# A change to a kernel

A Trainium2 kernel in raw Bass. Each change is traced through the code before it is run; then its result is given, and at the end why.

## The inputs

From the reference program:

~~~python
D_MODEL = 1024
BATCH = 1
SEQ = 512
DEPTH = 1
N_MIXERS = 3
HEAD_DIM = 64
N_HEADS = D_MODEL // HEAD_DIM
Q_DIM = N_HEADS * HEAD_DIM
Q_BLOCK = 128
ALIBI_MAX = 8.0
NORM_EPS = 1e-6
NEG_BIG = -1e30
FORCE_SCORE = 1e4
NSA_KV_HEADS = 4
NSA_GROUP = N_HEADS // NSA_KV_HEADS
NSA_KV_DIM = NSA_KV_HEADS * HEAD_DIM
CMP_BLOCK = 32
CMP_STRIDE = 16
CMP_HIDDEN = 256
SEL_BLOCK = 64
N_SELECT = 16
NSA_WINDOW = 512
NSA_IN = Q_DIM + 6 * NSA_KV_DIM + 3 * N_HEADS
SWA_KV_HEADS = 2
SWA_GROUP = N_HEADS // SWA_KV_HEADS
SWA_KV_DIM = SWA_KV_HEADS * HEAD_DIM
SWA_WINDOW = 128
SWA_IN = Q_DIM + 2 * SWA_KV_DIM
FOX_HEADS = N_HEADS
FOX_IN = 3 * Q_DIM + FOX_HEADS
D_FF = 2816
CONV_WIDTH = 3
N_NSA_LAYERS = (DEPTH - 0 + N_MIXERS - 1) // N_MIXERS
N_SWA_LAYERS = (DEPTH - 1 + N_MIXERS - 1) // N_MIXERS
N_FOX_LAYERS = (DEPTH - 2 + N_MIXERS - 1) // N_MIXERS
kernel_name = 'hybrid_nsa_swa_fox_convglu'
_drawn_inputs = setup_inputs
def setup_inputs(seed: int = 0) -> dict:
    key = jax.random.key(seed)
    k = jax.random.split(key, 20)
    def dense(kk, shape, fan_in):
        return jax.random.normal(kk, shape, jnp.float32) * fan_in ** -0.5
    def gain(kk, shape):
        return 1.0 + 0.05 * jax.random.normal(kk, shape, jnp.float32)
    return {
        'x': jax.random.normal(k[0], (BATCH, SEQ, D_MODEL), jnp.float32),
        'attn_norm': gain(k[1], (DEPTH, D_MODEL)),
        'mlp_norm': gain(k[2], (DEPTH, D_MODEL)),
        'final_norm': gain(k[3], (D_MODEL,)),
        'nsa_w_in': dense(k[4], (N_NSA_LAYERS, D_MODEL, NSA_IN), D_MODEL),
        'nsa_cmp_pos': 0.1 * jax.random.normal(k[5], (N_NSA_LAYERS, 2, CMP_BLOCK, HEAD_DIM), jnp.float32),
        'nsa_cmp_w1': dense(k[6], (N_NSA_LAYERS, 2, CMP_BLOCK * HEAD_DIM, CMP_HIDDEN), CMP_BLOCK * HEAD_DIM),
        'nsa_cmp_w2': dense(k[7], (N_NSA_LAYERS, 2, CMP_HIDDEN, HEAD_DIM), CMP_HIDDEN),
        'nsa_w_out': dense(k[8], (N_NSA_LAYERS, Q_DIM, D_MODEL), Q_DIM),
        'swa_w_in': dense(k[9], (N_SWA_LAYERS, D_MODEL, SWA_IN), D_MODEL),
        'swa_sinks': 0.5 * jax.random.normal(k[10], (N_SWA_LAYERS, N_HEADS), jnp.float32),
        'swa_w_out': dense(k[11], (N_SWA_LAYERS, Q_DIM, D_MODEL), Q_DIM),
        'fox_w_in': dense(k[12], (N_FOX_LAYERS, D_MODEL, FOX_IN), D_MODEL),
        'fox_f_bias': jax.random.uniform(k[13], (N_FOX_LAYERS, FOX_HEADS), jnp.float32, minval=2.0, maxval=5.0),
        'fox_w_out': dense(k[14], (N_FOX_LAYERS, Q_DIM, D_MODEL), Q_DIM),
        'mlp_w_up': dense(k[15], (DEPTH, D_MODEL, 2 * D_FF), D_MODEL),
        'mlp_conv_w': dense(k[16], (DEPTH, CONV_WIDTH, 2 * D_FF), CONV_WIDTH),
        'mlp_conv_b': 0.02 * jax.random.normal(k[17], (DEPTH, 2 * D_FF), jnp.float32),
        'mlp_w_down': dense(k[18], (DEPTH, D_FF, D_MODEL), D_FF),
    }
def setup_inputs(seed=0):
    import zlib
    import numpy as np
    out = dict(_drawn_inputs(seed))
    spreads = {}
    factors = {'mlp_conv_b': 4.121}
    for name, (base, spread) in spreads.items():
        noise = np.random.default_rng([zlib.crc32(name.encode()), seed]).standard_normal(out[name].shape)
        drawn = base * np.exp(spread * noise) if base else spread * noise
        out[name] = __import__('jax').numpy.asarray(drawn.astype(out[name].dtype))
    for name, factor in factors.items():
        out[name] = (out[name] * factor).astype(out[name].dtype)
    return out
~~~

## The kernel

This version passes the check below. Parts that the changes do not touch are left out, as marked.

~~~python
from contextlib import ExitStack
import concourse.bass as bass
from concourse import mybir
F32 = mybir.dt.float32
F32R = mybir.dt.float32r
ALU = mybir.AluOpType
ACT = mybir.ActivationFunctionType
AX = mybir.AxisListType.X
P = 128
T = 512
D = 1024
TB = T // P
KT = D // P
HD = 64
HEADS = D // HD
GROUPS = 4
R = HEADS // GROUPS
KV = GROUPS * HD
COL_KC, COL_VC, COL_KS, COL_VS, COL_KW, COL_VW, COL_GATE = (D + n * KV for n in range(7))
W_IN = COL_GATE + 3 * HEADS
COL_GATE_TILE = W_IN - P
GATE_ROW = P - 3 * HEADS
CMP, STRIDE = 32, 16
NC = T // STRIDE
TP = T + CMP // 2
CJ = CMP * HD // P
HID = 256
FF = 2816
FT = FF // P
EPS = 1e-6
SCALE = HD ** -0.5
MASKED = 1e32
GELU_C = 0.7978845608028654
SLOPE_STEP = 2.0 ** (-8.0 * R / HEADS)
RING = 4
N_GATE = 0
N_CMP = 1
N_FIRST = [N_CMP + GROUPS]
# ... lines 39 to 42 left out
N_GRP = N_CMP + GROUPS + 2 * CJ // RING
N_OUT = N_GRP + 4 * GROUPS
N_UP = N_OUT + KT
N_DOWN = N_UP + 2 * FT
N_END = N_DOWN + FT
UNITS = 2 * TB + 1
SCORE_UNITS = [[(0, 1)], [(0, 2)], [(0, 3)], [(0, 0), (1, 0)], [(1, 1)], [(1, 2)], [(1, 3)], 'compressed', None]
SCORED = len(SCORE_UNITS) - 1
U_WIN, U_CMP = 3, 7
STEPS = R * UNITS
AHEAD = 14
BEHIND = 3
W_HID = {-14: (0, 6), -13: (6, 9), -12: (9, 11), -11: (11, 13), -10: (13, 16)}
W_Q = {-9: (0, 2), -8: (2, 4), -7: (4, 6), -6: (6, 8)}
W_V = {-5: (0, 3), -4: (3, 6), -3: (6, 8)}
W_KC, W_GELU, W_GT = -13, -9, -5
TURN = BEHIND + 1
SC_RING, TR_RING, PT_RING = 2, 3, 4
PROJECT = [(4, 6), (12, 6), (22, 6), (30, 6)]
V_POS, V_CB = 0, 2 * CJ
V_A = V_CB + 2 * FT
V_CW = V_A
N_CONST = 11
def slot(n):
    return (n + 3) % RING
def slopes():
    return [2.0 ** (-8.0 * (r + 1) / HEADS) for r in range(R)]
def group_tile(G, i):
    return N_FIRST[i] if first_group(G) else N_GRP + i + RING * G
def first_group(G):
    return isinstance(G, int) and G == 0
def poff(i):
    return P * i * (i + 1) // 2
# ... lines 76 to 80 left out
def build(nc, x, attn_norm, mlp_norm, final_norm, nsa_w_in, cmp_pos, cmp_w1, cmp_w2, nsa_w_out, mlp_w_up, conv_w, conv_b, mlp_w_down, out):
    ctx = ExitStack()
    w_in, w_out, w_up, w_down = (w[0] for w in (nsa_w_in, nsa_w_out, mlp_w_up, mlp_w_down))
    with ctx:
# ... lines 85 to 96 left out
        def sem(name):
            return ctx.enter_context(nc.semaphore(name))
# ... lines 99 to 118 left out
        def region(specs, at=base):
            made = []
            for name, shape, dt in specs:
                t, at = sb(name, shape, dt, at=at)
                made.append(t)
            return made
# ... lines 125 to 129 left out
            ("gel", [P, 2, HID], F32), ("gel2", [P, 2, HID], F32),
            ("gTr", [P, GROUPS, 2, TB, NC], F32), ("w2d", [P, 2, 2, HD], F32), ("w2v", [P, 2, HD], F32),
            ("blk", [P, 2, CJ, GROUPS, NC], F32)], at=base + 3 * P * 4 + TB * D * 4)
        (qq, kk_h, kk_l, vv, vvc, prob, pt_h, pt_l, otmp, osum, oT_h, oT_l, sc_c, pbd, vT, mn, mn_c, sums, rs) = region([
            ("qq", [P, R, T], F32R), ("kk_h", [P, 2, T], F32R), ("kk_l", [P, 2, T], F32R),
            ("vv", [P, 2, TB, 2, HD], F32R), ("vvc", [P, 2, HD], F32R), ("prob", [P, 2, 2, poff(TB)], F32),
            ("pt_h", [P, PT_RING, T], F32R), ("pt_l", [P, PT_RING, T], F32R), ("otmp", [P, T], F32), ("osum", [P, 2, T], F32),
            ("oT_h", [P, KT, T], F32R), ("oT_l", [P, KT, T], F32R),
            ("sc_c", [P, 2, TB, NC], F32), ("pbd", [P, 2, TB, TB, NC], F32), ("vT", [P, T], F32),
            ("mn", [P, 2, 2 * TB], F32), ("mn_c", [P, 2, TB], F32), ("sums", [P, 2, 3, TB], F32), ("rs", [P, 2, 3, TB], F32)])
        aT_h, aT_l, conv, th, act, fgain, mgain = region([
            ("aT_h", [P, FT, T], F32R), ("aT_l", [P, FT, T], F32R),
            ("conv", [P, RING, T], F32), ("th", [P, 2, T], F32), ("act", [P, 2, T], F32), ("fgain", [P, D], F32), ("mgain", [P, D], F32)],
# ... lines 143 to 145 left out
        bank = [ctx.enter_context(nc.psum_tensor(f"bank{n}", [P, 512], F32)) for n in range(8)]
        pj = bank[0:2]
# ... lines 148 to 150 left out
        def kv_bank(G):
            return pj[1] if first_group(G) else pj[0]
# ... lines 153 to 157 left out
        again_in, mgain_in, fgain_in = sem("again_in"), sem("mgain_in"), sem("fgain_in")
# ... lines 159 to 161 left out
        wh_done, wl_done, tile_done = sem("wh_done"), sem("wl_done"), sem("tile_done")
        sq_done, mean_done, rstd_done, xn_done = sem("sq_done"), sem("mean_done"), sem("rstd_done"), sem("xn_done")
        vecT_ready, vec_done = sem("vecT_ready"), sem("vec_done")
        xT_ready, hT_h_done, hT_done = sem("xT_ready"), sem("hT_h_done"), sem("hT_done")
        pj_evac = sem("pj_evac")
        glT_done, gateT_ready, gate_tanh, gates_done = sem("glT_done"), sem("gateT_ready"), sem("gate_tanh"), sem("gates_done")
        c_copied = sem("c_copied")
        blks_done, blkh_done, blk_done = sem("blks_done"), sem("blkh_done"), sem("blk_done")
        gel_step, gel_tanh, gelT_ready, gT_done = sem("gel_step"), sem("gel_tanh"), sem("gelT_ready"), sem("gT_done")
        cmp_ready, kkch_done, cmp_done = sem("cmp_ready"), sem("kkch_done"), sem("cmp_done")
        bias_done, pbd_clear = sem("bias_done"), sem("pbd_clear")
        kvh_done, vT_done, gel_mid = sem("kvh_done"), sem("vT_done"), sem("gel_mid")
        vvc_done = sem("vvc_done")
        qh_done = sem("qh_done")
        scores_ready, masked, exp_done = sem("scores_ready"), sem("masked"), sem("exp_done")
        c_min, c_shifted, c_exp, c_sum = sem("c_min"), sem("c_shifted"), sem("c_exp"), sem("c_sum")
        recip_done, rs_done, p_scaled, diag_done = sem("recip_done"), sem("rs_done"), sem("p_scaled"), sem("diag_done")
# ... lines 179 to 186 left out
        C_MASKED = SC_RING
        C_TR = 2 * UNITS
        C_PT = TR_RING
        C_AV = PT_RING
        C_O = 2
        C_CONV = RING
        C_AH = 2
# ... lines 194 to 257 left out
        def _(pool):
# ... lines 259 to 289 left out
            def low(n, more=None):
                s = slot(n)
                pool.wait_ge(wh_done, n + 1 if more is None else n + 1 + RING * more)
                g.tensor_tensor(wl[:, s, :], raw[:, s, :], wh[:, s, :].bitcast(F32), ALU.subtract).then_inc(wl_done, 1)
            def scale(X, par, b):
                pool.wait_ge(rs_done, 3 * X + 1 + b)
                pool.sem_inc(scale_begun, 1)
                for i in range(TB):
                    p = prob[:, par, b, poff(i):poff(i) + (i + 1) * P]
                    g.tensor_scalar(p, p, rs[:, par, 1 + b, i:i + 1], 1.0, ALU.mult, ALU.mult).then_inc(p_scaled, 1)
            def scale_head(X, par):
                scale(X, par, 0)
                scale(X, par, 1)
            for t in range(TB):
                rms(0, t)
            low(N_GATE)
            for n in range(N_CMP, N_GRP + 2 * RING - 1):
                low(n)
            scale_head(0, 0)
            low(N_GRP + 2 * RING - 1)
            with pool.Fori(0, GROUPS - 1) as i:
                for r in range(R):
                    scale_head(R * i + r + 1, (r + 1) % 2)
                    low(N_GRP + 2 * RING + r, i)
            for r in range(R - 1):
                scale_head(R * (GROUPS - 1) + r + 1, (r + 1) % 2)
            for n in range(N_OUT + RING, N_UP):
                low(n)
            for t in range(TB):
                if t == TB - 1:
# ... lines 320 to 331 left out
        def _(act_):
            a = nc.scalar
            def high(n, more=None):
                s = slot(n)
                stream_wait(act_, n, more)
                if n >= RING:
                    act_.wait_ge(tile_done, n - RING + 1 if more is None else n - RING + 1 + RING * more)
                a.activation(wh[:, s, :], raw[:, s, :], ACT.Copy).then_inc(wh_done, 1)
# ... lines 340 to 348 left out
            for e in range(2):
                a.dma_start(w2d[:, :, e, :], cmp_w2[0, 0].rearrange("(h p) d -> p h d", p=P)).then_inc(w2_in, 16)
            a.dma_start(w2v[:, :, :], cmp_w2[0, 1].rearrange("(h p) d -> p h d", p=P)).then_inc(w2_in, 16)
            a.dma_start(mgain[:, :], mlp_norm.broadcast_to([P, D])).then_inc(mgain_in, 16)
            a.dma_start(fgain[:, :], final_norm.rearrange("(a d) -> a d", a=1).broadcast_to([P, D])).then_inc(fgain_in, 16)
            def square(which, t, junk):
                a.activation(junk, xs[:, t, :], ACT.Square, accum_out=sumsq[:, which, t:t + 1]).then_inc(sq_done, 1)
            def hT_high(which, t):
                for h in range(2):
                    act_.wait_ge(xT_ready, 2 * TB * which + 2 * t + h + 1)
                    a.activation(hT_h[:, 4 * h:4 * h + 4, t * P:(t + 1) * P], bank[2 * t + h][:, :].rearrange("p (k c) -> p k c", c=P), ACT.Copy)\
                        .then_inc(hT_h_done, 1)
# ... lines 361 to 391 left out
            def gelu_tanh(c):
                act_.wait_ge(gel_step, 4 * c + 3)
                a.activation(gel2[:, c, :], gel2[:, c, :], ACT.Tanh, scale=GELU_C).then_inc(gel_tanh, 1)
# ... lines 395 to 408 left out
            def pt_high(G, w):
                n = unit_cols(w)
                act_.wait_ge(tr_ready, STEPS * G + w + 1 + C_TR)
                act_.wait_ge(av_done, STEPS * G + w + 1)
                a.activation(pt_h[:, w % PT_RING, 0:n], tr[w % TR_RING][:, 0:n], ACT.Copy).then_inc(pth_done, 1)
            def o_copy(G, r):
                half = (r % 2) * HD
                act_.wait_ge(av_done, STEPS * G + UNITS * (r + 1) + C_AV)
                a.activation(otmp[half:half + HD, :], ob[r % 2][HD:P, :], ACT.Copy).then_inc(o_copied, 1)
            def o_high(G, r):
                half = (r % 2) * HD
                act_.wait_ge(o_summed, R * G + r + 1 + C_O)
                a.activation(oT_h[half:half + HD, bass.ds(2 * G + r // 2, 1), :], osum[half:half + HD, r % 2:r % 2 + 1, :], ACT.Copy)\
                    .then_inc(oh_done, 1)
            def q_high(G, q):
                act_.wait_ge(tile_done, group_tile(G, 2 * q) + 1)
                for e in range(2):
                    rows_ = slice(HD * e, HD * e + HD)
                    a.activation(qq[rows_, 2 * q + e, :], pj[0][rows_, :], ACT.Copy, scale=-SCALE).then_inc(qh_done, 1)
            def k_high(G, b):
                act_.wait_ge(tile_done, group_tile(G, 1) + 1)
                for half in (b, 1 - b):
                    a.activation(kk_h[HD * half:HD * half + HD, b, :], kv_bank(G)[HD * b:HD * b + HD, :], ACT.Copy).then_inc(kvh_done, 1)
            def v_copy(G):
                act_.wait_ge(tile_done, group_tile(G, 3) + 1)
                a.activation(vT[:, :], kv_bank(G)[:, :], ACT.Copy).then_inc(vT_done, 1)
            def v_high(G, b):
                act_.wait_ge(gateT_ready, G + 2)
                if b == 1:
                    act_.wait_ge(pj_evac, 6 * G + 5 + GROUPS)
                a.activation(vv[:, b, :, 0, :], kv_bank(G)[:, :].rearrange("p (t b d) -> p b t d", t=TB, b=2)[:, b, :, :], ACT.Copy).then_inc(kvh_done, 1)
            def steps(G, first, last, project_next):
                for w in range(first, last):
                    r, u = divmod(w, UNITS)
                    if w > BEHIND and u == BEHIND:
                        o_copy(G, r - 1)
                    if 0 <= w and (project_next or w < STEPS):
                        pt_high(G, w)
                    if 0 <= w + AHEAD - 1 and (project_next or w + AHEAD - 1 < STEPS):
                        exp_unit(G, w + AHEAD - 1)
                    if w > BEHIND and u == BEHIND:
                        o_high(G, r - 1)
                    for q in range(CJ // RING):
                        if w - 1 in W_HID and W_HID[w - 1][0] < RING * (q + 1) <= W_HID[w - 1][1]:
                            high(N_W1[1] + q + RING)
                    if w == W_KC + 1:
                        act_.wait_ge(cmp_ready, 1)
                        a.activation(kkc_h[:, :, :].rearrange("p g n -> p (g n)"), bank[6][:, 0:GROUPS * NC], ACT.Copy).then_inc(kkch_done, 1)
                    if w == W_GELU:
                        gelu_tanh(1)
                    if w == -5:
                        high(N_FIRST[2] + RING)
                        q_high(0, 1)
                    if w == -2:
                        v_copy(0)
                        high(N_FIRST[3] + RING)
                    if w in (-1, 0):
                        v_high(0, w + 1)
                    if not project_next:
                        continue
                    if w == 10:
                        act_.wait_ge(scores_ready, SCORED * (R * G + 2))
                        q_high(G + 1, 0)
                        high(N_GRP + 2 * RING, G)
                    if w == 18:
                        act_.wait_ge(scores_ready, SCORED * (R * G + 3) + U_WIN + 1)
                        k_high(G + 1, 0)
                        high(N_GRP + 2 * RING + 1, G)
                    if w == 20:
                        act_.wait_ge(scores_ready, SCORED * (R * G + 3) + U_CMP)
                        k_high(G + 1, 1)
                    if w == 28:
                        act_.wait_ge(scores_ready, SCORED * (R * G + 4))
                        q_high(G + 1, 1)
                        high(N_GRP + 2 * RING + 2, G)
                    if w == 36:
                        v_copy(G + 1)
                        high(N_GRP + 2 * RING + 3, G)
                    if w == 37:
                        act_.wait_ge(av_done, STEPS * G + STEPS - UNITS + TB + C_AV)
                        v_high(G + 1, 0)
                    if w == 38:
                        act_.wait_ge(av_done, STEPS * G + STEPS - 1 + C_AV)
                        v_high(G + 1, 1)
            high(N_FIRST[0] + RING)
            q_high(0, 0)
            for n in range(N_W1[0] + RING, N_W1[0] + RING + CJ // RING):
                high(n)
            gelu_tanh(0)
            high(N_FIRST[1] + RING)
            k_high(0, 0)
            k_high(0, 1)
            steps(0, -AHEAD, TURN, True)
            with act_.Fori(0, GROUPS - 1) as G:
                steps(G, TURN, STEPS + TURN, True)
            steps(GROUPS - 1, TURN, STEPS + TURN, False)
            for n in range(N_OUT + RING, N_UP):
                high(n)
            for t in range(TB):
                if t == TB - 1:
# ... lines 509 to 544 left out
        def _(dve):
# ... lines 546 to 608 left out
            def gelu(c):
                x_, y_ = gel[:, c, :], gel2[:, c, :]
                dve.wait_ge(tile_done, N_W1[c] + CJ // RING)
                v_.tensor_copy(x_, hid[c][:, 0:HID]).then_inc(gel_step, 1)
                dve.wait_ge(gel_step, 4 * c + 1)
                v_.tensor_tensor(y_, x_, x_, ALU.mult).then_inc(gel_step, 1)
                dve.wait_ge(gel_step, 4 * c + 2)
                v_.tensor_scalar(y_, y_, 0.044715, 1.0, ALU.mult, ALU.add).then_inc(gel_mid, 1)
                dve.wait_ge(gel_mid, 2 * c + 1)
                v_.tensor_tensor(y_, y_, x_, ALU.mult).then_inc(gel_step, 1)
            def gelu_end(c):
                x_, y_ = gel[:, c, :], gel2[:, c, :]
                dve.wait_ge(gel_tanh, c + 1)
                v_.tensor_scalar(y_, y_, 0.5, 0.5, ALU.mult, ALU.add).then_inc(gel_mid, 1)
                dve.wait_ge(gel_mid, 2 * c + 2)
                v_.tensor_tensor(x_, y_, x_, ALU.mult).then_inc(gel_step, 1)
# ... lines 625 to 662 left out
            def diagonal(G, r):
                par = r % 2
                X = R * G + r
# ... lines 666 to 669 left out
            def pt_low(G, w):
                n = unit_cols(w)
                dve.wait_ge(pth_done, STEPS * G + w + 1)
                s = w % PT_RING
                v_.tensor_tensor(pt_l[:, s, 0:n], tr[w % TR_RING][:, 0:n], pt_h[:, s, 0:n].bitcast(F32), ALU.subtract).then_inc(pt_done, 1)
            def o_sum(G, r):
                half = (r % 2) * HD
                dve.wait_ge(o_copied, R * G + r + 1)
                v_.tensor_tensor(osum[half:half + HD, r % 2, :], ob[r % 2][0:HD, :], otmp[half:half + HD, :], ALU.add).then_inc(o_summed, 1)
            def o_low(G, r):
                half = (r % 2) * HD
                dve.wait_ge(oh_done, R * G + r + 1)
                dst = (slice(half, half + HD), bass.ds(2 * G + r // 2, 1), slice(None))
                v_.tensor_tensor(oT_l[dst], osum[half:half + HD, r % 2:r % 2 + 1, :], oT_h[dst].bitcast(F32), ALU.subtract).then_inc(oT_done, 1)
            def q_low(G, q):
                for e in range(2):
                    rows_, other = slice(HD * e, HD * e + HD), slice(HD - HD * e, P - HD * e)
                    dve.wait_ge(qh_done, 4 * G + 2 * q + e + 1)
                    m = v_.scalar_tensor_tensor(qq[other, 2 * q + e, :], pj[0][rows_, :], -SCALE, qq[rows_, 2 * q + e, :].bitcast(F32),
                                                ALU.mult, ALU.subtract)
                m.then_inc(pj_evac, 1)
            def k_low(G, b):
                same, other = slice(HD * b, HD * b + HD), slice(HD - HD * b, P - HD * b)
                dve.wait_ge(kvh_done, 6 * G + 2 * b + 2)
                for dst in (same, other):
                    m = v_.tensor_tensor(kk_l[dst, b, :], kv_bank(G)[same, :], kk_h[same, b, :].bitcast(F32), ALU.subtract)
                m.then_inc(pj_evac, 1)
            def v_low(G, b):
                dve.wait_ge(kvh_done, 6 * G + 5 + b)
                v_.tensor_tensor(vv[:, b, :, 1, :], kv_bank(G)[:, :].rearrange("p (t b d) -> p b t d", t=TB, b=2)[:, b, :, :],
                                 vv[:, b, :, 0, :].bitcast(F32), ALU.subtract).then_inc(pj_evac, 1)
            def vc_split(G):
                v_.tensor_copy(vvc[:, 0:1, :], vvc_all[:, bass.ds(G, 1), :]).then_inc(vvc_done, 1)
                dve.wait_ge(vvc_done, 2 * G + 1)
                v_.tensor_tensor(vvc[:, 1:2, :], vvc_all[:, bass.ds(G, 1), :], vvc[:, 0:1, :].bitcast(F32), ALU.subtract).then_inc(vvc_done, 1)
            def steps(G, first, last, project_next):
                for w in range(first, last):
                    r, u = divmod(w, UNITS)
                    if w > BEHIND and u == BEHIND:
                        o_sum(G, r - 1)
                    if project_next or w + AHEAD < STEPS:
                        mask_unit(G, w + AHEAD)
                    if 0 <= w and (project_next or w < STEPS):
                        pt_low(G, w)
                    if w > BEHIND and u == BEHIND:
                        o_low(G, r - 1)
                    for before, what in ((8, 1), (4, 2), (3, 0), (2, None)):
                        X, rest = divmod(w + before, UNITS)
                        if rest == 0 and X >= 0 and (project_next or X < R):
                            row_scales(G, X, what) if what is not None else diagonal(G, X)
                    if w == W_KC + 1:
                        dve.wait_ge(kkch_done, 1)
                        v_.tensor_tensor(kkc_l[:, :, :].rearrange("p g n -> p (g n)"), bank[6][:, 0:nb],
                                         kkc_h[:, :, :].rearrange("p g n -> p (g n)").bitcast(F32), ALU.subtract).then_inc(cmp_done, 1)
                    if w == W_GELU:
                        gelu(1)
                    if w == W_GELU + 2:
                        gelu_end(1)
                    if w == W_GT + 1:
                        dve.wait_ge(gelT_ready, 2)
                        for rep in range(TB):
                            v_.tensor_copy(gTr[:, :, :, rep, :], bank[5][:, 0:2 * nb].rearrange("p (a g n) -> p g a n", a=2, g=GROUPS))\
                                .then_inc(gT_done, 1)
                    if w == -5:
                        q_low(0, 1)
                    if w in (-1, 0):
                        v_low(0, w + 1)
                    if w == 1:
                        dve.wait_ge(cmp_ready, 2)
                        v_.tensor_copy(vvc_all[:, :, :], bank[7][:, 0:GROUPS * HD].rearrange("p (g d) -> p g d", g=GROUPS)).then_inc(cmp_done, 1)
                        dve.wait_ge(cmp_done, 2)
                        vc_split(0)
                    if not project_next:
                        continue
                    if w == 10:
                        q_low(G + 1, 0)
                    if w == 18:
                        k_low(G + 1, 0)
                    if w == 20:
                        k_low(G + 1, 1)
                    if w == 28:
                        q_low(G + 1, 1)
                    if w in (37, 38):
                        v_low(G + 1, w - 37)
                    if w == STEPS + BEHIND:
                        dve.wait_ge(av_done, STEPS * G + STEPS + C_AV)
                        vc_split(G + 1)
            q_low(0, 0)
            gelu(0)
            gelu_end(0)
            v_.memset(pbd[:, :, :, :, :].rearrange("p a b c n -> p (a b c n)"), 0.0).then_inc(pbd_clear, 1)
            k_low(0, 0)
            k_low(0, 1)
# ... lines 763 to 815 left out
        def _(pe):
# ... lines 817 to 827 left out
            def project(n, dst, more=None, k0=0, k1=KT):
                if k0 == 0:
                    tile_ready(n, more)
                s = slot(n)
                for k in range(k0, k1):
                    c = slice(k * P, (k + 1) * P)
                    t_.matmul(dst[:, :], wh[:, s, c], hT_h[:, k, :], start=(k == 0), stop=False)
                    t_.matmul(dst[:, :], wh[:, s, c], hT_l[:, k, :], start=False, stop=False)
                    m = t_.matmul(dst[:, :], wl[:, s, c], hT_h[:, k, :], start=False, stop=(k == KT - 1))
                if k1 == KT:
                    m.then_inc(tile_done, 1)
# ... lines 839 to 872 left out
            def gelu_T(c):
                pe.wait_ge(gel_step, 4 * c + 4)
                for h in range(2):
                    m = t_.transpose(bank[4 + c][:, h * nb:h * nb + nb], gel[:, c, h * P:(h + 1) * P], ident[:, :])
                m.then_inc(gelT_ready, 1)
            def second(c):
                pe.wait_ge(gT_done, TB * c + 1)
                pe.wait_ge(w2_in, 48)
                if c == 0:
                    for h in range(2):
                        m = t_.matmul(bank[6][:, 0:nb], w2d[:, h, :, :].rearrange("p e d -> p (e d)"), gT[:, h, :], start=(h == 0), stop=(h == 1))
                else:
                    for g in range(GROUPS):
                        for h in range(2):
                            m = t_.matmul(bank[7][:, g * HD:(g + 1) * HD], gTr[:, g, h, :, :].rearrange("p r n -> p (r n)"), w2v[:, h, :],
                                          start=(h == 0), stop=(h == 1))
                m.then_inc(cmp_ready, 1)
# ... lines 890 to 926 left out
            def value_unit(G, w):
# ... lines 928 to 930 left out
                if u == 0:
                    pe.wait_ge(o_summed, R * G + r + 1)
                pe.wait_ge(pt_done, STEPS * G + w + 1 + C_PT)
                w_ = (vvc[:, :, :] if u == UNITS - 1 else vv[:, b, j, :, :]).rearrange("p a d -> p (a d)")
                dst = ob[r % 2][:, T - n:T]
                t_.matmul(dst, w_, pt_h[:, s, 0:n], start=(u == 0), stop=False)
                t_.matmul(dst, w_, pt_l[:, s, 0:n], start=False, stop=(u == UNITS - 1)).then_inc(av_done, 1)
            def evacuated_by(G, n):
                return 6 * G + n + GROUPS
            def evacuated(G, n):
                pe.wait_ge(pj_evac, evacuated_by(G, n))
            def v_transpose(G):
                pe.wait_ge(vT_done, G + 1)
                for t in range(TB):
                    m = t_.transpose(kv_bank(G)[:, t * P:(t + 1) * P], vT[:, t * P:(t + 1) * P], ident[:, :])
                m.then_inc(gateT_ready, 1)
            def steps(G, first, last, project_next):
                for w in range(first, last):
                    if w in W_HID:
                        hidden(1, *W_HID[w])
                    if w == W_KC:
                        second(0)
                    if w in W_Q:
                        project(N_FIRST[2], pj[0], None, *W_Q[w])
                    if w == W_GT:
                        gelu_T(1)
                    if w in W_V:
                        project(N_FIRST[3], pj[1], None, *W_V[w])
                    if w == -1:
                        v_transpose(0)
                    if w == 0:
                        second(1)
                    if project_next or w + AHEAD < STEPS:
                        for at, n in ((0, 2), (U_WIN, 3), (2 * UNITS, 4)):
                            if w + AHEAD == STEPS + at and at < 2 * UNITS:
                                evacuated(G + 1, n)
                            if w + AHEAD == at == 2 * UNITS:
                                evacuated(G, n)
                        if w + AHEAD == 0:
                            evacuated(0, 3)
                        if w < 0 and w + AHEAD == U_CMP:
                            pe.wait_ge(cmp_done, 1)
                        score_unit(G, w + AHEAD)
                    if w < 0:
                        continue
                    if w == 0:
                        pe.wait_ge(gT_done, 1 + TB)
                    if project_next or w < STEPS:
                        transpose_unit(G, w)
                    if project_next and w >= TURN:
                        for tile, out_ in enumerate((evacuated_by(G, 6), evacuated_by(G + 1, 1), evacuated_by(G + 1, 3), evacuated_by(G + 1, 4))):
                            at, over = PROJECT[tile]
                            k0, k1 = (min(KT, max(0, (w + d - at) * KT // over)) for d in (0, 1))
                            if k1 > k0:
                                if k0 == 0:
                                    pe.wait_ge(pj_evac, out_)
                                project(N_GRP + RING + tile, pj[0], G, k0, k1)
                        if w == 37:
                            v_transpose(G + 1)
                    if w == BEHIND:
                        evacuated(G, 5)
                        pe.wait_ge(cmp_done, 2)
                    if project_next and w == STEPS + BEHIND:
                        evacuated(G + 1, 5)
                    if w == TB + BEHIND:
                        evacuated(G, 6)
                        pe.wait_ge(vvc_done, 2 * G + 2)
                    if w >= BEHIND and w - BEHIND < (STEPS if not project_next else STEPS + 1):
                        value_unit(G, w - BEHIND)
            pe.wait_ge(pj_evac, GROUPS - 1)
            pe.wait_ge(c_copied, 2 * (GROUPS - 1))
            project(N_FIRST[0], pj[0])
            hidden(0)
            pe.wait_ge(pj_evac, GROUPS)
            pe.wait_ge(c_copied, 2 * GROUPS)
            project(N_FIRST[1], pj[1])
# ... lines 1007 to 1075 left out
_INS = ['x', 'attn_norm', 'mlp_norm', 'final_norm', 'nsa_w_in', 'nsa_cmp_pos', 'nsa_cmp_w1', 'nsa_cmp_w2', 'nsa_w_out',
        'mlp_w_up', 'mlp_conv_w', 'mlp_conv_b', 'mlp_w_down']
def kernel(**inputs):
# ... lines 1079 to 1084 left out
    for name in _INS:
        a = _np.ascontiguousarray(inputs[name])
        arrays[f"in_{name}"] = a
        args.append(nc.dram_tensor(f"in_{name}", a.shape, _mybir.dt.from_np(a.dtype), kind="ExternalInput").ap())
    args.append(nc.dram_tensor("out_x", (1, T, D), F32, kind="ExternalOutput").ap())
# ... lines 1090 to 1093 left out
~~~

## The check

Each version is built for the chip and then run in the instruction-level simulator with its race detector on. The run must end, and the outputs must be finite and agree with the reference within bounds. A version can fail by a data race, a semaphore race, a deadlock, NaN or inf, wrong values, a read of memory that it has not written, or a refusal by the build. The simulator fills memory that was never written with NaN and refuses most reads of bytes that still belong to an earlier tile.

## Change 1, to the kernel above

~~~diff
--- before.py
+++ after.py
@@ -56,9 +56,9 @@
 W_Q = {-9: (0, 2), -8: (2, 4), -7: (4, 6), -6: (6, 8)}
 W_V = {-5: (0, 3), -4: (3, 6), -3: (6, 8)}
 W_KC, W_GELU, W_GT = -13, -9, -5
-TURN = BEHIND + 1
+TURN = BEHIND + 3
 SC_RING, TR_RING, PT_RING = 2, 3, 4
-PROJECT = [(4, 6), (12, 6), (22, 6), (30, 6)]
+PROJECT = [(6, 4), (12, 4), (19, 5), (26, 5)]
 V_POS, V_CB = 0, 2 * CJ
 V_A = V_CB + 2 * FT
 V_CW = V_A
@@ -130,13 +130,15 @@
             ("gel", [P, 2, HID], F32), ("gel2", [P, 2, HID], F32),
             ("gTr", [P, GROUPS, 2, TB, NC], F32), ("w2d", [P, 2, 2, HD], F32), ("w2v", [P, 2, HD], F32),
             ("blk", [P, 2, CJ, GROUPS, NC], F32)], at=base + 3 * P * 4 + TB * D * 4)
-        (qq, kk_h, kk_l, vv, vvc, prob, pt_h, pt_l, otmp, osum, oT_h, oT_l, sc_c, pbd, vT, mn, mn_c, sums, rs) = region([
+        (qq, kk_h, kk_l, vv, vvc, prob, pt_h, pt_l, otmp, osum, oT_h, oT_l, sc_c, pbd, vT, mn, mn_c, sums, rs,
+         q_stage, k_stage, v_stage) = region([
             ("qq", [P, R, T], F32R), ("kk_h", [P, 2, T], F32R), ("kk_l", [P, 2, T], F32R),
             ("vv", [P, 2, TB, 2, HD], F32R), ("vvc", [P, 2, HD], F32R), ("prob", [P, 2, 2, poff(TB)], F32),
             ("pt_h", [P, PT_RING, T], F32R), ("pt_l", [P, PT_RING, T], F32R), ("otmp", [P, T], F32), ("osum", [P, 2, T], F32),
             ("oT_h", [P, KT, T], F32R), ("oT_l", [P, KT, T], F32R),
             ("sc_c", [P, 2, TB, NC], F32), ("pbd", [P, 2, TB, TB, NC], F32), ("vT", [P, T], F32),
-            ("mn", [P, 2, 2 * TB], F32), ("mn_c", [P, 2, TB], F32), ("sums", [P, 2, 3, TB], F32), ("rs", [P, 2, 3, TB], F32)])
+            ("mn", [P, 2, 2 * TB], F32), ("mn_c", [P, 2, TB], F32), ("sums", [P, 2, 3, TB], F32), ("rs", [P, 2, 3, TB], F32),
+            ("q_stage", [P, T], F32), ("k_stage", [P, T], F32), ("v_stage", [P, TB, 2, HD], F32)])
         aT_h, aT_l, conv, th, act, fgain, mgain = region([
             ("aT_h", [P, FT, T], F32R), ("aT_l", [P, FT, T], F32R),
             ("conv", [P, RING, T], F32), ("th", [P, 2, T], F32), ("act", [P, 2, T], F32), ("fgain", [P, D], F32), ("mgain", [P, D], F32)],
@@ -164,13 +166,14 @@
         vecT_ready, vec_done = sem("vecT_ready"), sem("vec_done")
         xT_ready, hT_h_done, hT_done = sem("xT_ready"), sem("hT_h_done"), sem("hT_done")
         pj_evac = sem("pj_evac")
+        staged, q_done, k_done, v_done = sem("staged"), sem("q_done"), sem("k_done"), sem("v_done")
         glT_done, gateT_ready, gate_tanh, gates_done = sem("glT_done"), sem("gateT_ready"), sem("gate_tanh"), sem("gates_done")
         c_copied = sem("c_copied")
         blks_done, blkh_done, blk_done = sem("blks_done"), sem("blkh_done"), sem("blk_done")
         gel_step, gel_tanh, gelT_ready, gT_done = sem("gel_step"), sem("gel_tanh"), sem("gelT_ready"), sem("gT_done")
         cmp_ready, kkch_done, cmp_done = sem("cmp_ready"), sem("kkch_done"), sem("cmp_done")
         bias_done, pbd_clear = sem("bias_done"), sem("pbd_clear")
-        kvh_done, vT_done, gel_mid = sem("kvh_done"), sem("vT_done"), sem("gel_mid")
+        kvh_done, gel_mid = sem("kvh_done"), sem("gel_mid")
         vvc_done = sem("vvc_done")
         qh_done = sem("qh_done")
         scores_ready, masked, exp_done = sem("scores_ready"), sem("masked"), sem("exp_done")
@@ -297,6 +300,13 @@
                 for i in range(TB):
                     p = prob[:, par, b, poff(i):poff(i) + (i + 1) * P]
                     g.tensor_scalar(p, p, rs[:, par, 1 + b, i:i + 1], 1.0, ALU.mult, ALU.mult).then_inc(p_scaled, 1)
+            def q_low(G, q):
+                for e in range(2):
+                    rows_, other = slice(HD * e, HD * e + HD), slice(HD - HD * e, P - HD * e)
+                    pool.wait_ge(qh_done, 4 * G + 2 * q + e + 1)
+                    g.tensor_tensor(qq[other, 2 * q + e, :], q_stage[rows_, :], qq[rows_, 2 * q + e, :].bitcast(F32), ALU.subtract)\
+                        .then_inc(q_done, 1)
+                    pool.wait_ge(q_done, 4 * G + 2 * q + e + 1)
             def scale_head(X, par):
                 scale(X, par, 0)
                 scale(X, par, 1)
@@ -305,14 +315,22 @@
             low(N_GATE)
             for n in range(N_CMP, N_GRP + 2 * RING - 1):
                 low(n)
+                for q in range(2):
+                    if n == N_FIRST[2 * q] + RING:
+                        pool.wait_ge(wl_done, n + 1)
+                        q_low(0, q)
             scale_head(0, 0)
-            low(N_GRP + 2 * RING - 1)
             with pool.Fori(0, GROUPS - 1) as i:
                 for r in range(R):
                     scale_head(R * i + r + 1, (r + 1) % 2)
-                    low(N_GRP + 2 * RING + r, i)
+                    if r % 2:
+                        pool.wait_ge(p_scaled, 2 * TB * (R * i + r + 2))
+                        q_low(i + 1, r // 2)
+                    low(N_GRP + 2 * RING - 1 + r, i)
             for r in range(R - 1):
                 scale_head(R * (GROUPS - 1) + r + 1, (r + 1) % 2)
+                if r == 0:
+                    low(N_OUT + RING - 1)
             for n in range(N_OUT + RING, N_UP):
                 low(n)
             for t in range(TB):
@@ -349,8 +367,6 @@
             for e in range(2):
                 a.dma_start(w2d[:, :, e, :], cmp_w2[0, 0].rearrange("(h p) d -> p h d", p=P)).then_inc(w2_in, 16)
             a.dma_start(w2v[:, :, :], cmp_w2[0, 1].rearrange("(h p) d -> p h d", p=P)).then_inc(w2_in, 16)
-            a.dma_start(mgain[:, :], mlp_norm.broadcast_to([P, D])).then_inc(mgain_in, 16)
-            a.dma_start(fgain[:, :], final_norm.rearrange("(a d) -> a d", a=1).broadcast_to([P, D])).then_inc(fgain_in, 16)
             def square(which, t, junk):
                 a.activation(junk, xs[:, t, :], ACT.Square, accum_out=sumsq[:, which, t:t + 1]).then_inc(sq_done, 1)
             def hT_high(which, t):
@@ -420,23 +436,36 @@
                 act_.wait_ge(o_summed, R * G + r + 1 + C_O)
                 a.activation(oT_h[half:half + HD, bass.ds(2 * G + r // 2, 1), :], osum[half:half + HD, r % 2:r % 2 + 1, :], ACT.Copy)\
                     .then_inc(oh_done, 1)
+            def q_copy(G, q):
+                act_.wait_ge(tile_done, group_tile(G, 2 * q) + 1)
+                if q or not first_group(G):
+                    act_.wait_ge(q_done, 4 * G + 2 * q)
+                a.activation(q_stage[:, :], pj[0][:, :], ACT.Copy, scale=-SCALE).then_inc(staged, 1)
             def q_high(G, q):
-                act_.wait_ge(tile_done, group_tile(G, 2 * q) + 1)
+                act_.wait_ge(staged, 5 * G + 1 + 2 * q)
                 for e in range(2):
                     rows_ = slice(HD * e, HD * e + HD)
-                    a.activation(qq[rows_, 2 * q + e, :], pj[0][rows_, :], ACT.Copy, scale=-SCALE).then_inc(qh_done, 1)
+                    a.activation(qq[rows_, 2 * q + e, :], q_stage[rows_, :], ACT.Copy).then_inc(qh_done, 1)
+            def k_copy(G):
+                act_.wait_ge(tile_done, group_tile(G, 1) + 1)
+                if not first_group(G):
+                    act_.wait_ge(k_done, 2 * G)
+                a.activation(k_stage[:, :], kv_bank(G)[:, :], ACT.Copy).then_inc(staged, 1)
             def k_high(G, b):
-                act_.wait_ge(tile_done, group_tile(G, 1) + 1)
+                act_.wait_ge(staged, 5 * G + 2)
                 for half in (b, 1 - b):
-                    a.activation(kk_h[HD * half:HD * half + HD, b, :], kv_bank(G)[HD * b:HD * b + HD, :], ACT.Copy).then_inc(kvh_done, 1)
+                    a.activation(kk_h[HD * half:HD * half + HD, b, :], k_stage[HD * b:HD * b + HD, :], ACT.Copy).then_inc(kvh_done, 1)
+            def vT_copy(G):
+                act_.wait_ge(tile_done, group_tile(G, 3) + 1)
+                a.activation(vT[:, :], kv_bank(G)[:, :], ACT.Copy).then_inc(staged, 1)
             def v_copy(G):
-                act_.wait_ge(tile_done, group_tile(G, 3) + 1)
-                a.activation(vT[:, :], kv_bank(G)[:, :], ACT.Copy).then_inc(vT_done, 1)
+                act_.wait_ge(gateT_ready, G + 2)
+                if not first_group(G):
+                    act_.wait_ge(v_done, 2 * G)
+                a.activation(v_stage[:, :, :, :], kv_bank(G)[:, :].rearrange("p (t b d) -> p t b d", t=TB, b=2), ACT.Copy).then_inc(staged, 1)
             def v_high(G, b):
-                act_.wait_ge(gateT_ready, G + 2)
-                if b == 1:
-                    act_.wait_ge(pj_evac, 6 * G + 5 + GROUPS)
-                a.activation(vv[:, b, :, 0, :], kv_bank(G)[:, :].rearrange("p (t b d) -> p b t d", t=TB, b=2)[:, b, :, :], ACT.Copy).then_inc(kvh_done, 1)
+                act_.wait_ge(staged, 5 * G + 5)
+                a.activation(vv[:, b, :, 0, :], v_stage[:, :, b, :], ACT.Copy).then_inc(kvh_done, 1)
             def steps(G, first, last, project_next):
                 for w in range(first, last):
                     r, u = divmod(w, UNITS)
@@ -446,7 +475,7 @@
                         pt_high(G, w)
                     if 0 <= w + AHEAD - 1 and (project_next or w + AHEAD - 1 < STEPS):
                         exp_unit(G, w + AHEAD - 1)
-                    if w > BEHIND and u == BEHIND:
+                    if w > BEHIND and u == BEHIND + 1 and r > 0:
                         o_high(G, r - 1)
                     for q in range(CJ // RING):
                         if w - 1 in W_HID and W_HID[w - 1][0] < RING * (q + 1) <= W_HID[w - 1][1]:
@@ -457,44 +486,57 @@
                     if w == W_GELU:
                         gelu_tanh(1)
                     if w == -5:
+                        q_copy(0, 1)
                         high(N_FIRST[2] + RING)
                         q_high(0, 1)
                     if w == -2:
+                        vT_copy(0)
+                        high(N_FIRST[3] + RING)
+                    if w == -1:
                         v_copy(0)
-                        high(N_FIRST[3] + RING)
-                    if w in (-1, 0):
-                        v_high(0, w + 1)
+                        v_high(0, 0)
+                    if w == 0:
+                        v_high(0, 1)
                     if not project_next:
                         continue
                     if w == 10:
+                        q_copy(G + 1, 0)
+                    if w == 11:
                         act_.wait_ge(scores_ready, SCORED * (R * G + 2))
                         q_high(G + 1, 0)
-                        high(N_GRP + 2 * RING, G)
-                    if w == 18:
+                    if w == 16:
+                        k_copy(G + 1)
+                    if w == 17:
                         act_.wait_ge(scores_ready, SCORED * (R * G + 3) + U_WIN + 1)
                         k_high(G + 1, 0)
-                        high(N_GRP + 2 * RING + 1, G)
                     if w == 20:
                         act_.wait_ge(scores_ready, SCORED * (R * G + 3) + U_CMP)
                         k_high(G + 1, 1)
-                    if w == 28:
+                    if w == 24:
+                        q_copy(G + 1, 1)
+                    if w == 25:
                         act_.wait_ge(scores_ready, SCORED * (R * G + 4))
                         q_high(G + 1, 1)
-                        high(N_GRP + 2 * RING + 2, G)
-                    if w == 36:
+                    if w == 31:
+                        vT_copy(G + 1)
+                    if w == 34:
                         v_copy(G + 1)
-                        high(N_GRP + 2 * RING + 3, G)
-                    if w == 37:
+                    if w == 35:
                         act_.wait_ge(av_done, STEPS * G + STEPS - UNITS + TB + C_AV)
                         v_high(G + 1, 0)
                     if w == 38:
                         act_.wait_ge(av_done, STEPS * G + STEPS - 1 + C_AV)
                         v_high(G + 1, 1)
+                    for i, at in enumerate((14, 23, 32, 41)):
+                        if w == at:
+                            high(N_GRP + 2 * RING + i, G)
+            q_copy(0, 0)
             high(N_FIRST[0] + RING)
             q_high(0, 0)
             for n in range(N_W1[0] + RING, N_W1[0] + RING + CJ // RING):
                 high(n)
             gelu_tanh(0)
+            k_copy(0)
             high(N_FIRST[1] + RING)
             k_high(0, 0)
             k_high(0, 1)
@@ -502,6 +544,9 @@
             with act_.Fori(0, GROUPS - 1) as G:
                 steps(G, TURN, STEPS + TURN, True)
             steps(GROUPS - 1, TURN, STEPS + TURN, False)
+            act_.wait_ge(v_done, 2 * GROUPS)
+            a.dma_start(mgain[:, :], mlp_norm.broadcast_to([P, D])).then_inc(mgain_in, 16)
+            a.dma_start(fgain[:, :], final_norm.rearrange("(a d) -> a d", a=1).broadcast_to([P, D])).then_inc(fgain_in, 16)
             for n in range(N_OUT + RING, N_UP):
                 high(n)
             for t in range(TB):
@@ -681,23 +726,15 @@
                 dve.wait_ge(oh_done, R * G + r + 1)
                 dst = (slice(half, half + HD), bass.ds(2 * G + r // 2, 1), slice(None))
                 v_.tensor_tensor(oT_l[dst], osum[half:half + HD, r % 2:r % 2 + 1, :], oT_h[dst].bitcast(F32), ALU.subtract).then_inc(oT_done, 1)
-            def q_low(G, q):
-                for e in range(2):
-                    rows_, other = slice(HD * e, HD * e + HD), slice(HD - HD * e, P - HD * e)
-                    dve.wait_ge(qh_done, 4 * G + 2 * q + e + 1)
-                    m = v_.scalar_tensor_tensor(qq[other, 2 * q + e, :], pj[0][rows_, :], -SCALE, qq[rows_, 2 * q + e, :].bitcast(F32),
-                                                ALU.mult, ALU.subtract)
-                m.then_inc(pj_evac, 1)
             def k_low(G, b):
                 same, other = slice(HD * b, HD * b + HD), slice(HD - HD * b, P - HD * b)
-                dve.wait_ge(kvh_done, 6 * G + 2 * b + 2)
-                for dst in (same, other):
-                    m = v_.tensor_tensor(kk_l[dst, b, :], kv_bank(G)[same, :], kk_h[same, b, :].bitcast(F32), ALU.subtract)
-                m.then_inc(pj_evac, 1)
+                for n, dst in enumerate((same, other)):
+                    dve.wait_ge(kvh_done, 6 * G + 2 * b + 1 + n)
+                    m = v_.tensor_tensor(kk_l[dst, b, :], k_stage[same, :], kk_h[same, b, :].bitcast(F32), ALU.subtract)
+                m.then_inc(k_done, 1)
             def v_low(G, b):
                 dve.wait_ge(kvh_done, 6 * G + 5 + b)
-                v_.tensor_tensor(vv[:, b, :, 1, :], kv_bank(G)[:, :].rearrange("p (t b d) -> p b t d", t=TB, b=2)[:, b, :, :],
-                                 vv[:, b, :, 0, :].bitcast(F32), ALU.subtract).then_inc(pj_evac, 1)
+                v_.tensor_tensor(vv[:, b, :, 1, :], v_stage[:, :, b, :], vv[:, b, :, 0, :].bitcast(F32), ALU.subtract).then_inc(v_done, 1)
             def vc_split(G):
                 v_.tensor_copy(vvc[:, 0:1, :], vvc_all[:, bass.ds(G, 1), :]).then_inc(vvc_done, 1)
                 dve.wait_ge(vvc_done, 2 * G + 1)
@@ -705,13 +742,13 @@
             def steps(G, first, last, project_next):
                 for w in range(first, last):
                     r, u = divmod(w, UNITS)
-                    if w > BEHIND and u == BEHIND:
+                    if u == BEHIND + 1 and r > 0:
                         o_sum(G, r - 1)
                     if project_next or w + AHEAD < STEPS:
                         mask_unit(G, w + AHEAD)
                     if 0 <= w and (project_next or w < STEPS):
                         pt_low(G, w)
-                    if w > BEHIND and u == BEHIND:
+                    if u == BEHIND + 2 and r > 0:
                         o_low(G, r - 1)
                     for before, what in ((8, 1), (4, 2), (3, 0), (2, None)):
                         X, rest = divmod(w + before, UNITS)
@@ -730,8 +767,6 @@
                         for rep in range(TB):
                             v_.tensor_copy(gTr[:, :, :, rep, :], bank[5][:, 0:2 * nb].rearrange("p (a g n) -> p g a n", a=2, g=GROUPS))\
                                 .then_inc(gT_done, 1)
-                    if w == -5:
-                        q_low(0, 1)
                     if w in (-1, 0):
                         v_low(0, w + 1)
                     if w == 1:
@@ -741,20 +776,17 @@
                         vc_split(0)
                     if not project_next:
                         continue
-                    if w == 10:
-                        q_low(G + 1, 0)
                     if w == 18:
                         k_low(G + 1, 0)
-                    if w == 20:
+                    if w == 21:
                         k_low(G + 1, 1)
-                    if w == 28:
-                        q_low(G + 1, 1)
-                    if w in (37, 38):
-                        v_low(G + 1, w - 37)
+                    if w == 36:
+                        v_low(G + 1, 0)
+                    if w == 39:
+                        v_low(G + 1, 1)
                     if w == STEPS + BEHIND:
                         dve.wait_ge(av_done, STEPS * G + STEPS + C_AV)
                         vc_split(G + 1)
-            q_low(0, 0)
             gelu(0)
             gelu_end(0)
             v_.memset(pbd[:, :, :, :, :].rearrange("p a b c n -> p (a b c n)"), 0.0).then_inc(pbd_clear, 1)
@@ -935,12 +967,11 @@
                 dst = ob[r % 2][:, T - n:T]
                 t_.matmul(dst, w_, pt_h[:, s, 0:n], start=(u == 0), stop=False)
                 t_.matmul(dst, w_, pt_l[:, s, 0:n], start=False, stop=(u == UNITS - 1)).then_inc(av_done, 1)
-            def evacuated_by(G, n):
-                return 6 * G + n + GROUPS
-            def evacuated(G, n):
-                pe.wait_ge(pj_evac, evacuated_by(G, n))
+            def split(G, queries, keys):
+                pe.wait_ge(q_done, 4 * G + 2 * queries)
+                pe.wait_ge(k_done, 2 * G + keys)
             def v_transpose(G):
-                pe.wait_ge(vT_done, G + 1)
+                pe.wait_ge(staged, 5 * G + 4)
                 for t in range(TB):
                     m = t_.transpose(kv_bank(G)[:, t * P:(t + 1) * P], vT[:, t * P:(t + 1) * P], ident[:, :])
                 m.then_inc(gateT_ready, 1)
@@ -951,6 +982,8 @@
                     if w == W_KC:
                         second(0)
                     if w in W_Q:
+                        if w - 1 not in W_Q:
+                            pe.wait_ge(staged, 2)
                         project(N_FIRST[2], pj[0], None, *W_Q[w])
                     if w == W_GT:
                         gelu_T(1)
@@ -961,13 +994,11 @@
                     if w == 0:
                         second(1)
                     if project_next or w + AHEAD < STEPS:
-                        for at, n in ((0, 2), (U_WIN, 3), (2 * UNITS, 4)):
-                            if w + AHEAD == STEPS + at and at < 2 * UNITS:
-                                evacuated(G + 1, n)
-                            if w + AHEAD == at == 2 * UNITS:
-                                evacuated(G, n)
-                        if w + AHEAD == 0:
-                            evacuated(0, 3)
+                        for at, queries, keys in ((0, 1, 1), (U_WIN, 1, 2), (2 * UNITS, 2, 2)):
+                            if w + AHEAD == STEPS + at:
+                                split(G + 1, queries, keys)
+                            if w + AHEAD == at < TURN + AHEAD:
+                                split(G, queries, keys)
                         if w < 0 and w + AHEAD == U_CMP:
                             pe.wait_ge(cmp_done, 1)
                         score_unit(G, w + AHEAD)
@@ -978,24 +1009,24 @@
                     if project_next or w < STEPS:
                         transpose_unit(G, w)
                     if project_next and w >= TURN:
-                        for tile, out_ in enumerate((evacuated_by(G, 6), evacuated_by(G + 1, 1), evacuated_by(G + 1, 3), evacuated_by(G + 1, 4))):
+                        for tile in range(4):
                             at, over = PROJECT[tile]
                             k0, k1 = (min(KT, max(0, (w + d - at) * KT // over)) for d in (0, 1))
                             if k1 > k0:
                                 if k0 == 0:
-                                    pe.wait_ge(pj_evac, out_)
+                                    pe.wait_ge(staged, 5 * (G + 1) + tile)
                                 project(N_GRP + RING + tile, pj[0], G, k0, k1)
-                        if w == 37:
+                        if w == 33:
                             v_transpose(G + 1)
                     if w == BEHIND:
-                        evacuated(G, 5)
+                        pe.wait_ge(v_done, 2 * G + 1)
                         pe.wait_ge(cmp_done, 2)
                     if project_next and w == STEPS + BEHIND:
-                        evacuated(G + 1, 5)
+                        pe.wait_ge(v_done, 2 * (G + 1) + 1)
                     if w == TB + BEHIND:
-                        evacuated(G, 6)
+                        pe.wait_ge(v_done, 2 * G + 2)
                         pe.wait_ge(vvc_done, 2 * G + 2)
-                    if w >= BEHIND and w - BEHIND < (STEPS if not project_next else STEPS + 1):
+                    if w >= BEHIND and w - BEHIND < (STEPS + TURN - BEHIND if project_next else STEPS):
                         value_unit(G, w - BEHIND)
             pe.wait_ge(pj_evac, GROUPS - 1)
             pe.wait_ge(c_copied, 2 * (GROUPS - 1))
~~~

### Trace

1. The hunks, in order.
- `TURN` 4→6; `PROJECT` restaged to (6,4),(12,4),(19,5),(26,5).
- `q_stage`, `k_stage`, `v_stage` (2048 B per partition each) end the attention region.
- Semaphores `staged`, `q_done`, `k_done`, `v_done` arrive; `vT_done` goes.
- Pool: `q_low` arrives, with waits on `wl_done` and `p_scaled`; `low` is reindexed.
- ACT: the `mgain`/`fgain` DMAs move after the groups; `q_copy`, `k_copy`, `vT_copy`, `v_copy` read PSUM, and the highs read the stages; new step numbers; `o_high` one unit later.
- DVE: `q_low` leaves; `k_low`/`v_low` read the stages; `o_sum`, `o_low` later.
- PE: `split` and `staged` replace `evacuated`; the `value_unit` bound is widened.

2. Layout. `qq` through `vv` end at 20480; `vvc` 20992; `prob` 41472; `pt_h`, `pt_l` 57856; `otmp` 59904; `osum` 64000; `oT_h`, `oT_l` 96768; `sc_c` 97792; `pbd` 101888; `vT` 103936; `mn` to `rs` 104224. The stages run 104224–106272, –108320 and –110368. In the later region `fgain` has offset 106496 and `mgain` 110592, ending at 114688. Its start is in omitted lines. If it starts at the same base, `fgain` overlies `k_stage` and `v_stage`, and `act_.wait_ge(v_done, 2 * GROUPS)` protects that: the eighth `v_low` follows every `k_low` on DVE and waited for ACT's `kvh_done`. The attention region still ends below that region's length. The early `gel` region's full extent is omitted, so overlap with the stages cannot be computed.

3. `staged` count. ACT order for group 0 is `q_copy(0,0)`, `k_copy(0)`, `q_copy(0,1)` at w=-5, `vT_copy` at -2, `v_copy` at -1: values 1 to 5. Later groups use w=10,16,24,31,34, giving 5G+1..5G+5. The readers ask for 5G+1+2q, 5G+2, 5G+4 and 5G+5, all matching. One engine increments it.

4. PSUM reuse. `project` tile t for G+1 waits `staged >= 5*(G+1)+t`: for G=0, tile 0 needs 5 (the v copy), tile 1 needs 6 (the q copy), then 7 and 8. Each is the copy emptying `pj[0]`. `v_transpose` waits for 5G+4, and `v_copy` for `gateT_ready` G+2. The first-group tile in `pj[0]` waits `staged >= 2`, covering `q_copy(0,0)` and also `k_copy(0)` before `W_V` rewrites `pj[1]`. Do the projections finish before their copies? Tile 0 runs w=6..9 with copy at 10; tile 1 12..15 and 16; tile 2 19..23 and 24; tile 3 26..30 and 31. The counts leave no unordered overwrite.

5. Stage reuse. `q_copy(G,q)` waits `q_done` 4G+2q, the preceding split's total: q=1 of group 0 needs 2, group 1 needs 4 and 6. `k_copy(1)` needs `k_done` 2 and `v_copy(1)` needs `v_done` 2; DVE supplies each twice per group. `q_high`, `k_high` and `v_high` wait on `staged` for same-engine reads after writes.

6. Pool `q_low` operands. Inputs `q_stage[rows_]` and `qq[rows_]` share a start and lie in SBUF; the output is the other half. Pool touches no PSUM, which the Trainium skill's PSUM page forbids. The formula is unchanged: the stage carries `-SCALE` already. Since `q_low` writes across halves, core skew matters: the GPSIMD page says consecutive Pool instructions are not ordered between cores. It is bracketed by `pool.wait_ge(wl_done, n + 1)` or `p_scaled`, and each half by `pool.wait_ge(q_done, 4 * G + 2 * q + e + 1)`. Head X=R*i+r+1 adds eight `p_scaled`, so 2*TB*(R*i+r+2) is exactly all heads through X.

7. Pool tile sequence. N_GRP=13 and N_OUT=29. The opening loop covers 1..19; the Fori covers 20+r+4i, hence 20..31; the tail adds 32; then 33 onward. None is skipped. ACT's highs are 21+i+4G at w=14,23,32,41; the last Fori trip reaches 32.

8. Could the longer Pool order close a cycle? In trip 0: `low(20)` uses the high at w=-2; `scale_head(2)` uses DVE row scales at w=10 and 14; `q_low(1,0)` uses `q_high` at w=11; `low(21)` the high at w=14. `scale_head(3)` follows w=23, then `low(22)` uses ACT w=23. `scale_head(4)` follows w=32, then `q_low(1,1)` uses w=25 and `low(23)` w=32. PE needs `q_done` 6 at w=22 and 8 at w=40. Diagonals of heads 3, 4 and 5 come at w=25, 34 and 43, after work that needs only earlier steps. The next trip's `low(24)` uses ACT w=41, before head 6's scaling at 46 and 50. No cycle appears in the printed waits.

9. `split` cases. In the prologue, 0 and 3 occur at w=-14 and -11, and 18 at w=4, allowed by `at < TURN + AHEAD` (20). For later groups 36, 39 and 54 occur at w=22, 25 and 40, all inside 6..41. K splitting is at DVE 18 and 21. Early `q_low(0,0)` and `q_low(0,1)` come after tiles 9 and 19, whose highs precede the matching `q_high`.

10. Does ACT overwrite old operands? `q_high(G+1,0)` waits for two scored heads. `k_high` at w=17 asks for unit 30, scored at PE 16; at w=20 for unit 33, scored at PE 19. `v_high` at 35 asks for unit 30's value, issued at PE 33; at 38 for unit 34, at PE 37. Pool's and DVE's low writes follow `qh_done` or `kvh_done`, so they inherit those waits. `k_low` waits 6G+2b+1+n, and its second input is the half made by the first high.

11. Loop seam. The prologue is w=-14..5, each trip 6..41. PE values are units 0..2 in the prologue and 3..38 in a trip; `STEPS + TURN - BEHIND` is 39. The final call stops at 35. V waits fall at w=39 and 7, before units 36 and 4; `v_low` is at 36 and 39. `o_copy` at 39, `o_sum` and `o_high` at 40, `o_low` at 41 fit even for the final head. ACT runs `pt_high(40)` and `exp_unit(53)` before waiting in `o_high`; DVE's `o_sum` is at the head of step 40, so neither waits behind the other. `r > 0` excludes w=4 and w=-5.

12. Removed waits. No printed line still names `vT_done`, `evacuated` or `evacuated_by`, and the remaining printed `pj_evac` waits stop at GROUPS. Omitted bodies may use `pj_evac`; no conclusion rests on them. DVE's new SBUF pairs `k_stage[same]`/`kk_h[same]` start in one quadrant, avoiding the Vector page's two-input hazard.

13. Forecast: a pass. The riskiest new access is Pool's cross-half write to `qq`; it is closed by `qh_done` before it, the `q_done` waits after it, and `split` on PE. Residual doubt lies in the omitted region layout and bodies.

Verdict before the run: it passes the check (chance of passing: 76 in 100).

### Result

The version passed the check.

## Why change 1 passed

A near version failed with a data race:

~~~text
RaceCondition: Serialization hazard (Pool instruction with Q7 core 4 writing SBUF partitions 64-79 then Pool instruction with Q7 core 0 writing SBUF partitions 64-79): the earlier instruction is Pool instruction #35 and engine Pool is only synchronized with Pool instructions through #31 when the current instruction issues; two Q7 cores both reading, or both writing, the same 16 SBUF partitions at the same time can corrupt data and hang the Pool engine (seen on trn2 hardware). Make the Pool engine wait for the earlier instruction's completion before it issues the current one.
Earlier instruction:
[cut]
~~~

From that version to this one:

~~~diff
--- before.py
+++ after.py
@@ -307,4 +307,5 @@
                     g.tensor_tensor(qq[other, 2 * q + e, :], q_stage[rows_, :], qq[rows_, 2 * q + e, :].bitcast(F32), ALU.subtract)\
                         .then_inc(q_done, 1)
+                    pool.wait_ge(q_done, 4 * G + 2 * q + e + 1)
             def scale_head(X, par):
                 scale(X, par, 0)
@@ -317,4 +318,5 @@
                 for q in range(2):
                     if n == N_FIRST[2 * q] + RING:
+                        pool.wait_ge(wl_done, n + 1)
                         q_low(0, q)
             scale_head(0, 0)
@@ -323,4 +325,5 @@
                     scale_head(R * i + r + 1, (r + 1) % 2)
                     if r % 2:
+                        pool.wait_ge(p_scaled, 2 * TB * (R * i + r + 2))
                         q_low(i + 1, r // 2)
                     low(N_GRP + 2 * RING - 1 + r, i)
@@ -726,6 +729,6 @@
             def k_low(G, b):
                 same, other = slice(HD * b, HD * b + HD), slice(HD - HD * b, P - HD * b)
-                dve.wait_ge(kvh_done, 6 * G + 2 * b + 1)
-                for dst in (same, other):
+                for n, dst in enumerate((same, other)):
+                    dve.wait_ge(kvh_done, 6 * G + 2 * b + 1 + n)
                     m = v_.tensor_tensor(kk_l[dst, b, :], k_stage[same, :], kk_h[same, b, :].bitcast(F32), ALU.subtract)
                 m.then_inc(k_done, 1)
~~~

The easiest place to break was Pool's new `q_low`. `low` and `scale` operands start at partition 0, so core 4 writes 64-79. `q_low` with e=0 writes `qq[other, ...]` from partition 64, so core 0 writes 64-79. In the near version only `qh_done` stood between them. That orders ACT's copies, not the earlier Pool instruction.

The message shows exactly this change of core, with the earlier instruction #35 and Pool synchronized only through #31. It names no lines. The pair is likely the `low(n)` before the early `q_low` and that call's e=0 write, since `scale_head` comes later. `pool.wait_ge(wl_done, n + 1)` closes it: tiles 0 to n give n+1 increments.

In the Fori, `pool.wait_ge(p_scaled, 2 * TB * (R * i + r + 2))` does the same after `scale_head`: 8 increments per head, heads 0 to X=R*i+r+1, hence 8*(X+1). `pool.wait_ge(q_done, 4 * G + 2 * q + e + 1)` guards the return to a start-0 `low`, where core 4 would again take 64-79. Those two hazards alone were not run.

The deciding rule, two cores both reading or both writing the same 16 partitions, comes from the message. The Trainium skill's GPSIMD page adds that consecutive Pool instructions do not form a barrier between cores.

On a chip. No chip run of this version is shown, and a pass in the simulator leaves that open.

The trace in hindsight. The forecast was right. Step 6 decided it, naming `wl_done`, `p_scaled` and `q_done` as the bracket around `q_low`; its 8 per head recounts correctly.

Step 4 is false in "Each is the copy emptying `pj[0]`": for G=0, value 5 is `v_copy(0)`, which reads `kv_bank(0)`, that is `pj[1]`. `pj[0]` was emptied by `q_copy(0,1)`, value 3, which 5 covers.

Step 13 is false in "closed by `qh_done` before it": that does not order Pool's earlier write; `wl_done` or `p_scaled` does.

Steps 2 and 12 left layout and omitted bodies open, and tiles 19 and 20 in steps 8 and 9 rest on left-out `N_FIRST` entries. The pass settles, for this simulator run, that no overlap or cycle there failed the check.

To carry over. When a Pool instruction whose operands start at partition 64 is put among Pool instructions starting at 0, check that Pool waits for the earlier one's completion at both changes, since different Q7 cores then take the same 16 partitions.
